# A change to a kernel

A Trainium2 kernel in raw Bass. Each change is traced through the code before it is run; then its result is given, and at the end why.

## The inputs

From the reference program:

~~~python
D_MODEL = 1024
BATCH = 1
SEQ = 256
DEPTH = 1
MEM_LEN = 256
CONV_CH = D_MODEL
CONV_K = 31
DIFF_HEADS = D_MODEL // 128
DIFF_HEAD_DIM = 64
DIFF_V_DIM = 2 * DIFF_HEAD_DIM
DIFF_WIDTH = DIFF_HEADS * DIFF_V_DIM
X_HEADS = 4
X_HEAD_DIM = D_MODEL // X_HEADS
X_WIDTH = X_HEADS * X_HEAD_DIM
N_BRANCH = 3
Q_BLOCK = 128
IN_SIZES = (
    2 * CONV_CH,
    CONV_CH,
    DIFF_WIDTH,
    DIFF_WIDTH,
    DIFF_WIDTH,
    DIFF_WIDTH,
    X_WIDTH,
    X_WIDTH,
    N_BRANCH * D_MODEL,
)
IN_COLS = sum(IN_SIZES)
IN_SPLITS = tuple(int(c) for c in np.cumsum(IN_SIZES)[:-1])
D_MIX = D_MODEL
SB_HEADS = 8
SB_HEAD_DIM = 64
D_SB = SB_HEADS * SB_HEAD_DIM
D_RG = D_MIX - D_SB
RG_BLOCKS = 8
RG_BLOCK_DIM = D_RG // RG_BLOCKS
CONV_WIDTH = 4
RG_C = 8.0
D_IN_PROJ = 3 * D_SB + 2 * D_RG
PEER_HEADS = 8
PEER_N_KEYS = 128
PEER_N_EXPERTS = PEER_N_KEYS * PEER_N_KEYS
PEER_D_KEY = 256
PEER_HALF = PEER_D_KEY // 2
PEER_TOPK = 16
TOKEN_CHUNK = 128
EPS = 1e-6
def setup_inputs(seed=0):
    out = dict(first_inputs(seed))
    for name, value in second_inputs(seed + 1).items():
        if name != "x":
            out[name + "_2"] = value
    return out
def setup_inputs(seed=0):
    import zlib
    import numpy as np
    out = dict(_drawn_inputs(seed))
    spreads = {}
    factors = {'mem_norm_g': 7.937,
     'conv_dw_b': 3.051,
     'conv_ln_g': 2.833,
     'conv_ln_b': 5.416,
     'diff_qn_g': 2.732,
     'diff_kn_g': 2.849,
     'lambda_q2': 200.0,
     'x_qn_g': 8.0,
     'x_kn_g': 8.0,
     'q_norm_2': 5.853,
     'k_norm_2': 5.684,
     'rg_b_a_2': 37.653,
     'rg_b_x_2': 23.326,
     'out_norm_sb_2': 12.649,
     'out_norm_rg_2': 13.187,
     'norm_ffn_2': 12.388,
     'lambda_q1': 3.922,
     'diff_subln_g': 3.641}
    for name, (base, spread) in spreads.items():
        noise = np.random.default_rng([zlib.crc32(name.encode()), seed]).standard_normal(out[name].shape)
        drawn = base * np.exp(spread * noise) if base else spread * noise
        out[name] = __import__('jax').numpy.asarray(drawn.astype(out[name].dtype))
    for name, factor in factors.items():
        out[name] = (out[name] * factor).astype(out[name].dtype)
    return out
~~~

## The kernel

This version passes the check below. Parts that the changes do not touch are left out, as marked.

~~~python
from contextlib import ExitStack
from functools import partial
from itertools import chain
import concourse.bass as bass
from concourse import mybir
P = 128
F32 = mybir.dt.float32
F32R = mybir.dt.float32r
U32 = mybir.dt.uint32
ALU = mybir.AluOpType
ACT = mybir.ActivationFunctionType
AX = mybir.AxisListType.X
LN = "natural_log"
LN_EXP, EXP_TANH = "natural_log_exp_and_others", "exp_and_others"
SQRT, GELU_TANH = "sqrt_and_others", "gelu_apprx_tanh_and_others"
T = 256
TT = T // P
D = 1024
KT = D // P
SLOT = 512
PIECE = 256
PIECES = SLOT // PIECE
# ... lines 23 to 36 left out
PEER_KEYS = 128
PEER_TOPK = 16
PEER_SIDES = 2 * PEER_HEADS
# ... lines 40 to 51 left out
VECTOR_AT = {}
# ... lines 53 to 55 left out
class Marks:
# ... lines 57 to 59 left out
    def sem(self, kind):
        if kind not in self.sems:
            self.sems[kind] = self.semaphore(kind)
        return self.sems[kind]
    def mark(self, kind, key=None, *others, by=1):
        value = self.values[kind] = self.values.get(kind, 0) + by
        for name in (("#" + kind, value), (kind, key), *others):
            self.names[name] = kind, value
        return self.sem(kind), by
# ... lines 69 to 73 left out
class Ring:
# ... lines 75 to 77 left out
    def take(self, use, place=None):
        i = self.n % len(self.buffers) if place is None else place
        self.n = i + 1
        self.place[use], self.prior[use], self.holder[i] = i, self.holder[i], use
        return self.buffers[i]
    def ap(self, use):
        return self.buffers[self.place[use]]
    def free(self, use):
        prior = self.prior[use]
        return None if prior is None else (self.name + " free", prior)
# ... lines 88 to 109 left out
    slots, slot = [], {}
# ... lines 111 to 149 left out
    for p, (s, part) in enumerate(pieces):
        s.pieces.append(p)
    return slots, slot, pieces
def build(nc, known, x, mem, vectors, weights, rg_w_a, rg_w_x, norm_ffn, sub_keys_t, experts,
          out):
    with ExitStack() as ctx:
# ... lines 156 to 160 left out
        mark, now, at = marks.mark, marks.now, marks.at
# ... lines 162 to 170 left out
        work = Ring("work", [work_two[:, 0:4 * T], work_one[:, :], work_two[:, 4 * T:8 * T]])
        probs = Ring("probs", [sb(f"probs{i}", [2, 384]) for i in range(2)])
        probs_t = Ring("probs_t", [early_small[:, 640 + i * 512:1152 + i * 512] for i in range(2)])
        ident, ones, ones64, later = (sb(n, [P]) for n in (
# ... lines 175 to 181 left out
            return [sb(f"{name}_{part}", [KT, columns], F32R, space) for part in ("hi", "lo")]
# ... lines 183 to 189 left out
        banks = Ring("bank", [psum(f"bank{i}", 512) for i in range(2)])
# ... lines 191 to 194 left out
        def tiles4(ap):
            return ap.rearrange("p (j t) -> p j t", j=4)
        def flat(ap):
            return ap.rearrange("p k t -> p (k t)")
        def v(name, i=0, n=1):
            first = VECTOR_AT[name][0]
# ... lines 201 to 215 left out
        inv_rms = {name: (cols(2 * TT).rearrange("p (h t) -> p h t", h=2), cols(TT))
# ... lines 217 to 235 left out
        y_tm, x_res, h3 = tm(big[3]), tm(big[5]), tm(big[3])
# ... lines 237 to 239 left out
        keys = big[7][:, :].rearrange("p (s n) -> p s n", s=PEER_SIDES)
# ... lines 241 to 243 left out
        drive, geluT = (tiles4(big[4][:, i * 4 * T:(i + 1) * 4 * T]) for i in range(2))
# ... lines 245 to 250 left out
        SB_GROUPS = {"A": (0, (0, 1, 2, 3)), "B0": (1, (0, 1)), "B1": (1, (2, 3))}
        scores = {(t, i): half_of(flat(conv_acc[:, :, :]).rearrange("p (h n) -> p h n", h=16),
# ... lines 253 to 256 left out
        top_i = small[:, 32:64].bitcast(U32).rearrange("p (s k) -> p s k", s=2)
        top_f = small[:, 64:96].rearrange("p (s k) -> p s k", s=2)
# ... lines 259 to 261 left out
        place_f = [small[:, 192 + 16 * i:208 + 16 * i] for i in range(2)]
# ... lines 263 to 267 left out
        expert = [sel[:, t * 128:(t + 1) * 128].bitcast(U32) for t in range(TT)]
# ... lines 269 to 273 left out
        slots, slot, pieces = weight_slots()
# ... lines 275 to 278 left out
        for use, place in (("x", 0), ("mem", 1), ("diff", 1), ("xg", 1), ("conv", 0), ("y", 1),
                           ("b2", 0), ("mix", 1), ("h3", 0)):
            pairs.take(use, place)
        for use in ("x sq0", "x sq1", "lambda", "th0", "th1", "mem sq0", "mem sq1", "q0", "k0",
                    "q1", "k1", "xq0", "xq1", "xk0", "xk1", "dn0", "dn1", "dg0", "dg1", "xg0",
                    "xg1", "mean", "var0", "var1", "rs", "z0", "z1", "cg0", "cg1", "xp0", "xp1",
                    "cp0", "cp1", "b2 sq0", "b2 sq1", "q2", "k2", "sbA", "sbB0", "mix rg",
                    "sbB1", "mix sA", "mix sB"):
            work.take(use)
        for use in (*(f"d{h}" for h in range(DIFF_HEADS)), *(f"x{h}" for h in range(X_HEADS))):
            probs.take(use)
            probs_t.take(use)
        HEAD_NORMS = {}
# ... lines 292 to 303 left out
        FIRST_UNDER = slot["pq1"].pieces[0]
# ... lines 305 to 325 left out
        heads = [(t, h) for i in range(4) for t in range(TT) for h in (2 * i, 2 * i + 1)]
        picks = [(t, h * PEER_TOPK + j) for t, h in heads for j in range(PEER_TOPK)]
# ... lines 328 to 331 left out
        for g in range(ALL_PICKS):
            UV.take(g)
        HALVED = (ALL_PICKS - 2, ALL_PICKS - 1)
        LAST = ALL_PICKS - 1
        final_sum = {t: max(g for g in range(LAST) if picks[g][0] == t) for t in range(TT)}
        half_rows = experts.rearrange("n (h d) -> (n h) d", h=2)
# ... lines 338 to 343 stand in the diff
        b2_scales, b2_inv = (work.ap("b2 sq1")[:, i * SLOT:i * SLOT + T] for i in range(2))
        b2_inv4 = b2_inv.unsqueeze(1).to_broadcast([P, 4, T])
        def pe(e):
            W = Reached(at)
            def products(s, part):
                unit = units.ap(s.name)
                in_hi, in_lo = pairs.ap(s.pair)
                p = s.pieces[part]
                for wait in W(("lo", p if p else "first half"),
# ... lines 353 to 360 left out
                for a, b in tiles:
                    if s.token_major:
                        k, here, to = (s.order[part * KT // PIECES + a], slice(b * P, (b + 1) * P),
# ... lines 364 to 367 left out
                    else:
                        k, here, to = (s.order[b], slice(a * P, (a + 1) * P),
# ... lines 370 to 373 left out
                    first, final = k == s.order[0], k == s.order[-1]
                    for wait in W(("in_lo", s.pair, k), ("lo", p) if k >= KT // 2 else None):
# ... lines 376 to 518 left out
            def sb_logits(g, place):
                t, some = SB_GROUPS[g]
                unit = units.take(f"sb{g}", place)
                here = slice(t * P, (t + 1) * P)
# ... lines 523 to 554 left out
            def sb_values(g):
                t, some = SB_GROUPS[g]
# ... lines 557 to 584 left out
            def mix_sums(t):
# ... lines 586 to 592 left out
                for wait in W(("added up", "mix rg"), ("added up", name),
# ... lines 594 to 598 left out
            def by_tile(s, part, t, out, ready, first, final, done=()):
                in_hi, in_lo = pairs.ap(s.pair)
                here = slice(t * P, (t + 1) * P)
                w_hi, w_lo = (by_tokens(w) for w in split.ap(s.pieces[part]))
                for wait in W(("lo", s.pieces[part]), ready):
# ... lines 604 to 625 left out
            def turn_tile(t, place):
                name = f"h3 turn{t}"
                unit = units.take(name, place)
                for wait in W(("x2", t), units.free(name), ("ident", None)):
                    e.wait_ge(*wait)
                for half in range(2):
                    for k in range(4 * half, 4 * half + 4):
                        m = e.transpose(unit[:, k * P:(k + 1) * P],
                                        x_res[:, t, k * P:(k + 1) * P], ident[:, :])
                    m.then_inc(*mark("turned", ("h3", t, half)))
            def first_queries(part, t):
                name = ("first queries", t)
                if part == 0:
                    banks.take(name)
                    for wait in W(banks.free(name)):
                        e.wait_ge(*wait)
                by_tile(slot["pq0"], part, t, banks.ap(name)[:, :], ("in_lo", "h3", (part, t)),
# ... lines 643 to 665 stand in the diff
                    units.take(("y", t), t)
                unit = units.ap(("y", t))
                for wait in W(("diag", g), ("row", g) if g in HALVED else None,
                              units.free(("y", t)) if first else None):
                    e.wait_ge(*wait)
                for half in range(2):
                    m = e.matmul(unit[:, half * 512:(half + 1) * 512], diag_places[g % 12],
                                 UV.ap(g)[:, D + half * 512:D + (half + 1) * 512],
                                 start=first, stop=g == final_sum[t])
# ... lines 675 to 741 left out
            mix_out("rg", 0, 0, 1)
            sb_values("A")
            mix_out("rg", 0, 1, 2)
# ... lines 745 to 748 left out
            sb_values("B1")
            mix_out("sb", 1, 0)
            mix_out("rg", 1, 0)
            mix_sums(1)
            mix_out("rg", 1, 1)
            turn_tile(0, 1)
# ... lines 755 to 764 stand in the diff
            score(0, [1])
            for g in range(LAST):
                add_value(g)
                i, at_pick = under(g)
                if i and at_pick == 4:
                    units.take(f"pq{i}", 2)
                    groups = products(slot[f"pq{i}"], 0)
                if i and at_pick == 22:
                    groups = products(slot[f"pq{i}"], 1)
# ... lines 774 to 777 left out
                if i and at_pick == 37:
                    score(i)
        def act(e):
            W = Reached(at)
            held = [None]
            def table(*sets):
                if held[0] not in sets:
                    e.preload_act_table_set(sets[0])
                    held[0] = sets[0]
            def hi(p):
                if p < PIECES_ALL:
                    before_it = split.prior[p]
                    for wait in W(("loaded", p),
                                  None if before_it is None else ("piece", before_it)):
                        e.wait_ge(*wait)
                    e.copy(split.ap(p)[0][:, :, :], raw.ap(p)[:, :, :]).then_inc(*mark("hi", p))
            def first_hi(half):
# ... lines 795 to 797 left out
                e.copy(split.ap(0)[0][:, k, :], w_raw[0][:, k, :]).then_inc(
# ... lines 799 to 804 left out
            def inverse_rms(name, src, ready):
                halves, ss = inv_rms[name]
                junk = work.ap(f"{name} sq1")
                for half in range(2):
                    c = slice(half * SLOT, (half + 1) * SLOT)
                    for wait in W(ready(half), work.free(f"{name} sq1"), ("const", None)):
# ... lines 811 to 813 left out
                i.then_inc(*mark("squares", name, ("work free", f"{name} sq1")))
# ... lines 815 to 817 left out
                e.activation(ss, ss, ACT.Sqrt, bias=EPS6, scale=1.0 / D).then_inc(
                    *mark("root", name))
            def scale_tokens(name, dst, src):
                for half in range(2):
# ... lines 822 to 824 left out
                    e.activation(dst[:, 1, c], src[:, 1, c], ACT.Copy,
                                 scale=inv_rms[name][1][:, 1:2]).then_inc(
                        *mark("scaled_act", (name, half), ("scaled", name, half, 1)))
            def turn_input(pair, gain=None, ahead_of=(None, None), halves=range(2)):
                in_hi = pairs.ap(pair)[0]
                for half in halves:
# ... lines 831 to 833 left out
                    for bank in range(2):
# ... lines 835 to 843 left out
                        else:
                            for j in range(2):
                                to = (2 * bank + j) * T
                                e.activation(in_hi[:, k0 + j, :], unit[:, to:to + T], ACT.Copy,
                                             scale=v(gain, k0 + j)).then_inc(
# ... lines 849 to 876 left out
            def head_copy_by_tokens(name):
# ... lines 878 to 880 left out
                if name in ("q2", "k2"):
                    for wait in W(("inverse", "b2")):
                        e.wait_ge(*wait)
                    for t in range(TT):
                        a = e.activation(dst[:, t, :], tm(units.ap(name))[:, t, :], ACT.Copy,
                                         scale=inv_rms["b2"][1][:, t:t + 1])
# ... lines 887 to 906 left out
            def head_roots_by_tokens(name):
# ... lines 908 to 912 left out
                e.activation(head_rms, head_rms, ACT.Ln, bias=EPS6,
                             scale=1.0 / HEAD_NORMS[name][3]).then_inc(*mark("ln", name))
# ... lines 915 to 918 left out
            def head_gains(name):
# ... lines 920 to 923 left out
                for j in range(per_head):
                    a = e.activation(dst[:, j:4:per_head, :], unit[:, j:4:per_head, :], ACT.Copy,
                                     scale=gain[:, j:j + 1])
                a.then_inc(*mark("gained", name, ("normed", name),
                                ("unit free", name + " turn")))
            def log_mean(name, n, mean_over):
# ... lines 930 to 933 left out
                e.activation(sq[:, 0:n], unit[:, 0:n], ACT.Ln, bias=EPS6,
                             scale=1.0 / mean_over).then_inc(
# ... lines 936 to 1018 left out
            def half_tanh(name):
# ... lines 1020 to 1022 left out
                e.activation(work.ap(name)[:, :], units.ap(name)[:, :], ACT.Tanh,
                             scale=0.5).then_inc(*mark("tanh", name))
            def conv_silu(half):
# ... lines 1026 to 1028 left out
                e.activation(tiles4(work.ap(f"z{half}")[:, :]), half_of(conv_acc, half), ACT.Tanh,
                             scale=2.0).then_inc(*mark("tanh", f"z{half}"))
# ... lines 1031 to 1046 left out
            def sb_attended(g):
                t, some = SB_GROUPS[g]
                here = slice(t * P, (t + 1) * P)
# ... lines 1050 to 1068 left out
            def mix_root(t):
# ... lines 1070 to 1074 left out
                e.activation(dst, src, ACT.Sqrt, bias=EPS6, scale=1.0 / D_SB).then_inc(
                    *mark("root", f"mix{t}", ("bank free", f"mix sums{t}")))
            def tile_squares(t):
# ... lines 1078 to 1080 left out
                e.activation(h3[:, t, :], x_res[:, t, :], ACT.Square, accum_out=ss).then_inc(
                    *mark("squares", ("h3", t)))
            def tile_root(t):
                ss = inv_rms["h3"][1][:, t:t + 1]
                table(SQRT)
                for wait in W(("squares", ("h3", t))):
                    e.wait_ge(*wait)
                e.activation(ss, ss, ACT.Sqrt, bias=EPS6, scale=1.0 / D).then_inc(
                    *mark("root", ("h3", t)))
            def turned_tile(t):
                here, unit = slice(t * P, (t + 1) * P), units.ap(f"h3 turn{t}")
                for half in range(2):
                    for wait in W(("turned", ("h3", t, half)), pairs.free("h3")):
                        e.wait_ge(*wait)
                    for k in range(4 * half, 4 * half + 4):
                        a = e.activation(pairs.ap("h3")[0][:, k, here], unit[:, k * P:(k + 1) * P],
# ... lines 1097 to 1131 stand in the diff
                for wait in W(("lowest", head)):
                    e.wait_ge(*wait)
                e.activation(weight[t][:, h * PEER_TOPK:(h + 1) * PEER_TOPK], best, ACT.Exp,
                             bias=lowest[t][:, h:h + 1],
                             accum_out=total[t][:, h:h + 1]).then_inc(*mark("pick_exps", head))
            def spread_value(g):
                t, n = picks[g]
                here = coef[t][:, n:n + 1]
                table(GELU_TANH)
                for wait in W(("dot", g)):
                    e.wait_ge(*wait)
                e.activation(here, here, ACT.Gelu_apprx_tanh).then_inc(*mark("gelu", g))
# ... lines 1144 to 1148 left out
                e.activation(diag_places[g % 12], ident[:, :], ACT.Copy, scale=here).then_inc(
# ... lines 1150 to 1157 left out
            for wait in W(("pool consts", None), ("ident", None)):
                e.wait_ge(*wait)
            e.copy(ident_r[:, :], ident[:, :])
            e.copy(mask_r[:, :], mask).then_inc(*mark("mask_r"))
# ... lines 1162 to 1168 left out
            e.activation(rg_u, rg_u, ACT.Exp, scale=-1.0).then_inc(*mark("lam_exp"))
            for s in slots[:4]:
                ahead(s)
                if s.name[:2] == "ub":
# ... lines 1173 to 1176 left out
                    e.activation(work.ap(f"th{i}")[:, :], units.ap(s.name)[:, :], ACT.Tanh,
                                 scale=0.5).then_inc(
# ... lines 1179 to 1247 left out
            e.activation(work.ap("mean")[:, 0:T], units.ap("mean")[:, 0:T], ACT.Copy,
                         scale=1.0 / D).then_inc(*mark("mean", None, ("unit free", "mean")))
# ... lines 1250 to 1261 left out
            e.activation(rs, units.ap("variance")[:, 0:T], ACT.Ln, bias=EPS5,
                         scale=1.0 / D).then_inc(*mark("ln", "rs", ("unit free", "variance")))
# ... lines 1264 to 1304 left out
            e.activation(inv_rms["b2"][1], inv_rms["b2"][1], ACT.Sqrt, bias=EPS6,
                         scale=1.0 / D).then_inc(*mark("root", "b2"))
            for wait in W(("inverse", "b2"), ("squares", "b2")):
                e.wait_ge(*wait)
            for t in range(TT):
                a = e.activation(b2_scales[:, t * P:(t + 1) * P], ident[:, :], ACT.Copy,
                                 scale=inv_rms["b2"][1][:, t:t + 1])
            a.then_inc(*mark("token scales"))
            def piece(name, part):
                return slot[name].pieces[part]
# ... lines 1315 to 1351 left out
            for wait in W(("g2 scaled", None)):
                e.wait_ge(*wait)
            e.activation(geluT, geluT, ACT.Gelu_apprx_tanh).then_inc(*mark("rg_gelu"))
# ... lines 1355 to 1358 left out
            for wait in W(("slot", "v2"), ("inverse", "b2")):
                e.wait_ge(*wait)
            for t in range(TT):
                a = e.activation(v2_tm[:, t, :], tm(units.ap("v2"))[:, t, :], ACT.Copy,
                                 scale=inv_rms["b2"][1][:, t:t + 1])
# ... lines 1364 to 1373 left out
            hi(piece("w1", 1))
# ... lines 1375 to 1379 left out
            mix_squares("mix sB", mixed[:, 0:4, P:T], [("attended", "sbB1")])
            mix_root(1)
            tile_squares(0)
            hi(piece("pq0", 0))
            turned_tile(0)
            hi(piece("pq0", 1))
# ... lines 1386 to 1404 stand in the diff
                if i and i > 1 and at_pick == 1:
                    hi(piece(f"pq{i}", 0))
                if i and at_pick == 18:
                    hi(piece(f"pq{i}", 1))
                if i and at_pick == 36:
# ... lines 1410 to 1418 left out
        def dve(e):
# ... lines 1420 to 1422 left out
            def lo(p):
                if p < PIECES_ALL:
                    hi_part, lo_part = split.ap(p)
                    for wait in W(("hi", p)):
                        e.wait_ge(*wait)
                    e.tensor_tensor(lo_part[:, :, :], raw.ap(p)[:, :, :],
                                    hi_part[:, :, :].bitcast(F32), ALU.subtract).then_inc(
                        *mark("lo", p))
            def first_lo(half):
                k = slice(half * KT // 2, (half + 1) * KT // 2)
                hi_part, lo_part = split.ap(0)
                for wait in W(("hi", 0 if half else "first half")):
                    e.wait_ge(*wait)
                e.tensor_tensor(lo_part[:, k, :], w_raw[0][:, k, :], hi_part[:, k, :].bitcast(F32),
                                ALU.subtract).then_inc(*mark("lo", 0 if half else "first half"))
# ... lines 1438 to 1531 left out
            def scale_slot(name, dst, kind, *done):
                for wait in W(("slot", name), ("b2 inv", None)):
                    e.wait_ge(*wait)
                e.tensor_tensor(dst, tiles4(units.ap(name)[:, :]), b2_inv4, ALU.mult).then_inc(
                    *mark(kind, name, ("unit free", name), *done))
# ... lines 1537 to 1592 left out
                e.tensor_scalar(top, top, -1.0, None, ALU.mult).then_inc(*mark("tops", name))
# ... lines 1594 to 1624 left out
                e.tensor_scalar(top, top, -1.0, None, ALU.mult).then_inc(*mark("tops", name))
# ... lines 1626 to 1673 left out
            def branch(name, i, which):
                gates, part = columns_of(merge[which], i), columns_of(y_tm, i)
                unit = tm(units.ap(f"{name}{i}"))
                first = name == "dp"
# ... lines 1678 to 1718 left out
            def mix_inverse(t):
                here = mix_inv[:, 3:4] if t else mix_inv[:, 0:3]
# ... lines 1721 to 1723 left out
            def add_out(half, t):
                name = f"{half}{t} out"
                by = (rg_inv if half == "rg" else sb_inv)[t]
                for wait in W(("out", half, t), ("mix inverse", t if half == "sb" else 0),
# ... lines 1728 to 1733 left out
            def turned_tile(t):
                in_hi, in_lo = pairs.ap("h3")
                here, name = slice(t * P, (t + 1) * P), f"h3 turn{t}"
                for half in range(2):
                    for wait in W(("in_hi", ("h3", t, half))):
                        e.wait_ge(*wait)
                    some = range(4 * half, 4 * half + 4)
                    for k in some:
                        i = e.scalar_tensor_tensor(
                            out=in_lo[:, k, here], in0=units.ap(name)[:, k * P:(k + 1) * P],
                            scalar=ffn_gain_cm[:, k:k + 1], in1=in_hi[:, k, here].bitcast(F32),
                            op0=ALU.mult, op1=ALU.subtract)
                    i.then_inc(*mark("in_lo", None, ("in_lo", "h3", (half, t)),
                                     *([("in_lo", "h3", k) for k in some] if t else []),
                                     *([("unit free", name)] if half else [])))
            def tile_inverse(t):
                ss = inv_rms["h3"][1][:, t:t + 1]
                for wait in W(("root", ("h3", t))):
                    e.wait_ge(*wait)
                e.reciprocal(ss, ss).then_inc(*mark("inverse", ("h3", t)))
            def normed_tile(t):
                for wait in W(("inverse", ("h3", t)), ("ffn gain", None)):
                    e.wait_ge(*wait)
                e.scalar_tensor_tensor(
                    out=h3[:, t, :], in0=x_res[:, t, :], scalar=inv_rms["h3"][1][:, t:t + 1],
                    in1=ffn_gain, op0=ALU.mult, op1=ALU.mult).then_inc(*mark("h3", t))
            def top(values, out_s, out_i, eights, *ready):
                for n in eights:
                    c = slice(8 * n, 8 * n + 8)
                    for wait in W(now("choose") if "choose" in marks.values else ("sq", "mix sB"), *ready):
                        e.wait_ge(*wait)
                    if n:
                        e.match_replace(values, out_s[:, 0:8], values, -3.0e38).then_inc(
                            *mark("choose"))
                        for wait in W(now("choose")):
                            e.wait_ge(*wait)
                    e.max(out_s[:, c], values).then_inc(*mark("choose"))
                    for wait in W(now("choose")):
                        e.wait_ge(*wait)
                    e.max_index(out_i[:, c], out_s[:, c], values).then_inc(*mark("choose"))
            def choose(head, eights=(0, 1)):
                t, h = heads[head]
                side_n = 8 * (eights[-1] + 1)
                some = slice(8 * eights[0], side_n)
                n = 8 * len(eights)
                sums = cand[:, 0:side_n * side_n]
# ... lines 1780 to 1795 stand in the diff
                for wait in W(now("choose")):
                    e.wait_ge(*wait)
                if eights[-1]:
                    e.tensor_scalar(lowest[t][:, h:h + 1], best[:, 0:1], -1.0, None,
                                    ALU.mult).then_inc(*mark("choose", None, ("lowest", head)))
                for side, (op, by) in enumerate((
                        (ALU.logical_shift_right, side_n.bit_length() - 1),
                        (ALU.bitwise_and, side_n - 1))):
                    e.tensor_scalar(part_i[side][:, some], pos[:, some], by, None, op).then_inc(
                        *mark("choose"))
                    for wait in W(now("choose")):
                        e.wait_ge(*wait)
                    e.tensor_copy(part_f[:, side, some], part_i[side][:, some]).then_inc(
                        *mark("choose"))
                yield
                for wait in W(now("choose")):
                    e.wait_ge(*wait)
                grid = [P, n, side_n]
                for side in range(2):
                    e.tensor_tensor(both[:, side],
                                    iota16[:, 0:side_n].unsqueeze(1).to_broadcast(grid),
                                    part_f[:, side, some].unsqueeze(2).to_broadcast(grid),
                                    ALU.is_equal).then_inc(*mark("choose"))
                    yield
                for wait in W(now("choose")):
                    e.wait_ge(*wait)
                for side in range(2):
                    e.tensor_tensor(both[:, side], both[:, side],
                                    top_f[:, side, 0:side_n].unsqueeze(1).to_broadcast(grid),
                                    ALU.mult).then_inc(*mark("choose"))
                    yield
                for wait in W(now("choose")):
                    e.wait_ge(*wait)
                for side in range(2):
                    e.tensor_reduce(place_f[side][:, some], both[:, side], AX, ALU.add).then_inc(
                        *mark("choose"))
                    yield
# ... lines 1833 to 1841 stand in the diff
                    n = len(HALVED)
                    e.scalar_tensor_tensor(out=row_f, in0=place_f[0][:, -n:],
                                           scalar=float(PEER_KEYS), in1=place_f[1][:, -n:],
                                           op0=ALU.mult, op1=ALU.add).then_inc(*mark("choose"))
                    for wait in W(now("choose")):
                        e.wait_ge(*wait)
                    e.scalar_tensor_tensor(out=half_row[0], in0=row_f, scalar=1.0, in1=row_f,
                                           op0=ALU.mult, op1=ALU.add)
                    e.scalar_tensor_tensor(out=half_row[1], in0=row_f, scalar=2.0,
                                           in1=ones[:, 0:n], op0=ALU.mult, op1=ALU.add).then_inc(
                        *mark("choose", None, ("half rows", None)))
                if eights[-1]:
                    for wait in W(("pick_exps", head)):
# ... lines 1855 to 1857 left out
            def dot_product(g):
                t, n = picks[g]
                row_u = UV.ap(g)[:, 0:D]
                for wait in W(("row u" if g in HALVED else "row", g), ("h3", t)):
# ... lines 1862 to 1865 left out
            def weigh(g):
                t, n = picks[g]
                h = n // PEER_TOPK
                here = coef[t][:, n:n + 1]
                for wait in W(("gelu", g), ("chosen", g // PEER_TOPK)):
# ... lines 1871 to 2071 left out
            e.reciprocal(ss, ss).then_inc(*mark("inverse", "b2"))
            def piece(name, part):
                return slot[name].pieces[part]
# ... lines 2075 to 2080 left out
            for k in range(RG_WIDTH):
                for j in range(RG_TILES):
                    tap, src = v("conv_w_2", j * RG_WIDTH + k), xr[:, j, k:k + T]
                    done = [("xc", j)] if k == RG_WIDTH - 1 else []
                    for wait in W(*([("rg tap", j, k - 1)] if k else
# ... lines 2086 to 2093 left out
                    s.then_inc(*mark("rg_tap", None, ("rg tap", j, k), *done))
# ... lines 2095 to 2098 left out
            lo(piece("g2", 1))
# ... lines 2100 to 2106 left out
            e.tensor_scalar(gate_r, gate_r, -1.0, 0.0, ALU.mult, ALU.max).then_inc(*mark("rest"))
            head_squares_by_tokens("k2")
            for wait in W(("gates", 1)):
                e.wait_ge(*wait)
            e.scalar_tensor_tensor(out=drive, in0=gate_i, scalar=1.0, in1=xc, op0=ALU.add,
                                   op1=ALU.mult).then_inc(*mark("rg_step", None, ("rg mix", None)))
# ... lines 2113 to 2118 stand in the diff
                                   op1=ALU.mult).then_inc(*mark("rg_step"))
            e.wait_ge(*at(now("rg_step"))[1:])
            for j in range(RG_TILES):
# ... lines 2122 to 2128 stand in the diff
            e.tensor_tensor(half_of(mixed, 1), half_of(mixed, 1), geluT, ALU.mult).then_inc(
                *mark("rg out"))
            lo(piece("w0", 0))
            mix_lo(4, rg_gain, slice(0, T), "rg")
            sb_log_weights("A")
            sb_log_weights("B0")
            sb_suffix("A")
            lo(piece("w1", 0))
            sb_suffix("B0")
            sb_log_weights("B1")
            lo(piece("w0", 1))
            mix_lo(0, sb_gain, slice(0, P), "sA")
            sb_suffix("B1")
            lo(piece("w1", 1))
            mix_inverse(0)
            mix_lo(0, sb_gain, slice(P, T), "sB")
            add_out("rg", 0)
            mix_inverse(1)
            add_out("sb", 0)
# ... lines 2148 to 2164 stand in the diff
                    steps = choose(choose_at[g])
# ... lines 2166 to 2171 stand in the diff
                    add_values(0)
                i, at_pick = under(g)
                if g == 8:
                    normed_tile(1)
                if i and i > 1 and at_pick == 3:
                    lo(piece(f"pq{i}", 0))
                if i and at_pick == 19:
                    lo(piece(f"pq{i}", 1))
# ... lines 2180 to 2183 left out
        def pool(e):
# ... lines 2185 to 2205 left out
            def add_up(name, n):
                a = work.ap(name)
                for wait in W(("sq", name)):
                    e.wait_ge(*wait)
                e.tensor_tensor(a[:, 0:2 * n], a[:, 0:2 * n], a[:, 2 * n:4 * n],
                                ALU.add).then_inc(*mark("pool_step"))
                e.wait_ge(*at(now("pool_step"))[1:])
                e.tensor_tensor(a[:, 0:n], a[:, 0:n], a[:, n:2 * n], ALU.add).then_inc(
# ... lines 2214 to 2220 stand in the diff
                    out=UV.ap(g), out_offset=None, in_=experts,
                    in_offset=bass.IndirectOffsetOnAxis(ap=expert[t][:, n:n + 1], axis=0)
                    ).then_inc(*mark(f"gather{g % len(rows)}", None, ("row", g), by=16))
            def gather_half(g, half):
                i = HALVED.index(g)
                for wait in W(("half rows", None), UV.free(g)):
# ... lines 2227 to 2232 left out
            e.memset(ident[:, :], 0.0).then_inc(*mark("pool_step"))
# ... lines 2234 to 2350 left out
~~~

## The check

Each version is built for the chip and then run in the instruction-level simulator with its race detector on. The run must end, and the outputs must be finite and agree with the reference within bounds. A version can fail by a data race, a semaphore race, a deadlock, NaN or inf, wrong values, a read of memory that it has not written, or a refusal by the build. The simulator fills memory that was never written with NaN and refuses most reads of bytes that still belong to an earlier tile. The race detector takes semaphore waits and drains, with what follows from them, as order. Queue order serves between TensorE's matmuls and transposes, except in the row-tile case below; on another engine it does not order a compute instruction's write after an earlier compute instruction's read, whatever the distance. It also counts as data races, when nothing orders them, two engines on one PSUM bank and 32-partition quadrant, reads included; two matmuls from different row tiles of one tiling mode into one bank and quadrant; and two Pool instructions in which different Q7 cores both read or both write the same 16 partitions, the cores being counted from each operand's start partition. A wait on an engine's compute instruction covers its earlier compute instructions. Most reads of SBUF or PSUM bytes last written under another tensor's name are refused, padding included.

## Change 1, to the kernel above

~~~diff
--- before.py
+++ after.py
@@ -338,6 +338,8 @@
         queries, queries_free = tiles4(work_one[:, :]), ("work free", work.holder[1])
         choose_at = {0: 1, 8: 2, 20: 3,
                      **{PEER_TOPK * (head - 2) + 6: head for head in range(4, len(heads))}}
+        def parts_of(i, t):
+            return (slice(0, 2), slice(2, 4)) if (i, t) == (0, 0) else (slice(0, 4),)
         def under(g):
             i = g // GROUP + 1
             return (i, g % GROUP) if i < 4 else (None, None)
@@ -643,23 +645,27 @@
                         part == 0, part == 1, [("slot", ("pq0", t))] if part else ())
             def turn_queries(t):
                 bank = banks.take(("turn queries", t))
-                for wait in W(("queries_tm", t), banks.free(("turn queries", t)), ("ident", None)):
-                    e.wait_ge(*wait)
-                for j in range(4):
-                    m = e.transpose(bank[:, j * P:(j + 1) * P], queries[:, j, t * P:(t + 1) * P],
-                                    ident[:, :])
-                m.then_inc(*mark("queries_turned", t))
+                for n, part in enumerate(parts_of(0, t)):
+                    for wait in W(("queries_tm", (t, n)), banks.free(("turn queries", t)),
+                                  ("ident", None)):
+                        e.wait_ge(*wait)
+                    for j in range(part.start, part.stop):
+                        m = e.transpose(bank[:, j * P:(j + 1) * P],
+                                        queries[:, j, t * P:(t + 1) * P], ident[:, :])
+                    m.then_inc(*mark("queries_turned", (t, n)))
             def score(i, tiles=range(TT)):
                 for t in tiles:
                     bank = banks.take(("score", i, t))
-                    for wait in W(("queries", (i, t)), ("keys", None),
-                                  banks.free(("score", i, t))):
-                        e.wait_ge(*wait)
-                    for j in range(4):
-                        m = e.matmul(bank[:, j * P:(j + 1) * P],
-                                     queries[:, j, t * P:(t + 1) * P], keys[:, 4 * i + j, :],
-                                     start=True, stop=True)
-                    m.then_inc(*mark("side_scores", (i, t), *([("scored", i)] if t else [])))
+                    for n, part in enumerate(parts_of(i, t)):
+                        for wait in W(("queries", (i, t, n)), ("keys", None),
+                                      banks.free(("score", i, t))):
+                            e.wait_ge(*wait)
+                        for j in range(part.start, part.stop):
+                            m = e.matmul(bank[:, j * P:(j + 1) * P],
+                                         queries[:, j, t * P:(t + 1) * P], keys[:, 4 * i + j, :],
+                                         start=True, stop=True)
+                        m.then_inc(*mark("side_scores", (i, t, n),
+                                         *([("scored", i)] if t else [])))
             def add_value(g):
                 t, first = picks[g][0], g == first_pick[picks[g][0]]
                 if first:
@@ -755,10 +761,10 @@
             mix_out("sb", 0, 1, 0)
             mix_out("sb", 1, 1)
             first_queries(0, 0)
-            turn_tile(1, 2)
             first_queries(1, 0)
             turn_queries(0)
             score(0, [0])
+            turn_tile(1, 2)
             first_queries(0, 1)
             first_queries(1, 1)
             turn_queries(1)
@@ -1097,35 +1103,41 @@
                                          ACT.Copy, scale=ffn_gain_cm[:, k:k + 1])
                     a.then_inc(*mark("in_hi", ("h3", t, half)))
             def first_queries_copy(t):
-                here = queries[:, :, t * P:(t + 1) * P]
                 for wait in W(("slot", ("pq0", t)), queries_free):
                     e.wait_ge(*wait)
-                e.copy(here, tiles4(banks.ap(("first queries", t))[:, :])).then_inc(
-                    *mark("queries_tm", t, ("bank free", ("first queries", t))))
+                for n, part in enumerate(parts_of(0, t)):
+                    e.copy(queries[:, part, t * P:(t + 1) * P],
+                           tiles4(banks.ap(("first queries", t))[:, :])[:, part, :]).then_inc(
+                        *mark("queries_tm", (t, n),
+                              *([("bank free", ("first queries", t))] if part.stop == 4 else [])))
             def turned_queries_copy(t):
-                here = queries[:, :, t * P:(t + 1) * P]
-                for wait in W(("queries_turned", t)):
-                    e.wait_ge(*wait)
-                e.copy(here, tiles4(banks.ap(("turn queries", t))[:, :])).then_inc(
-                    *mark("queries", (0, t), ("bank free", ("turn queries", t))))
+                for n, part in enumerate(parts_of(0, t)):
+                    for wait in W(("queries_turned", (t, n))):
+                        e.wait_ge(*wait)
+                    e.copy(queries[:, part, t * P:(t + 1) * P],
+                           tiles4(banks.ap(("turn queries", t))[:, :])[:, part, :]).then_inc(
+                        *mark("queries", (0, t, n),
+                              *([("bank free", ("turn queries", t))] if part.stop == 4 else [])))
             def score_copies(i, tiles=range(TT)):
                 for t in tiles:
-                    for wait in W(("side_scores", (i, t)), ("inverse", ("h3", t)),
-                                  ("rg out", None) if i == 0 else ("h3", 1),
-                                  ("chosen", heads.index((t, 2 * i - 3))) if i >= 2 else None):
-                        e.wait_ge(*wait)
-                    e.activation(scores[t, i],
-                                 banks.ap(("score", i, t))[:, :].rearrange(
-                                     "p (s n) -> p s n", s=4), ACT.Copy,
-                                 scale=inv_rms["h3"][1][:, t:t + 1]).then_inc(
-                        *mark("side_ready", (i, t), ("bank free", ("score", i, t))))
+                    for n, part in enumerate(parts_of(i, t)):
+                        for wait in W(("side_scores", (i, t, n)), ("inverse", ("h3", t)),
+                                      ("rg out", None) if i == 0 else ("h3", 1),
+                                      ("chosen", heads.index((t, 2 * i - 3))) if i >= 2 else None):
+                            e.wait_ge(*wait)
+                        e.activation(scores[t, i][:, part, :],
+                                     banks.ap(("score", i, t))[:, :].rearrange(
+                                         "p (s n) -> p s n", s=4)[:, part, :], ACT.Copy,
+                                     scale=inv_rms["h3"][1][:, t:t + 1]).then_inc(
+                            *mark("side_ready", (i, t, n),
+                                  *([("bank free", ("score", i, t))] if part.stop == 4 else [])))
             def queries_copy(i):
                 for t in range(TT):
                     c = slice(t * P, (t + 1) * P)
                     for wait in W(("slot", f"pq{i}"), ("scored", i - 1)):
                         e.wait_ge(*wait)
                     e.copy(queries[:, :, c], tiles4(units.ap(f"pq{i}")[:, :])[:, :, c]).then_inc(
-                        *mark("queries", (i, t), *([("unit free", f"pq{i}")] if t else [])))
+                        *mark("queries", (i, t, 0), *([("unit free", f"pq{i}")] if t else [])))
             def choose_exp(head):
                 t, h = heads[head]
                 table(EXP_TANH, LN_EXP)
@@ -1386,19 +1398,20 @@
             tile_root(0)
             tile_squares(1)
             tile_root(1)
-            turned_tile(1)
             first_queries_copy(0)
             turned_queries_copy(0)
             score_copies(0, [0])
+            turned_tile(1)
+            choose_exp(0)
+            table(GELU_TANH)
             first_queries_copy(1)
             turned_queries_copy(1)
             score_copies(0, [1])
-            hi(FIRST_UNDER)
-            choose_exp(0)
-            table(GELU_TANH)
             exp_at = {5: 1, **{g + 9: head for g, head in choose_at.items() if g}}
             for g in range(ALL_PICKS):
                 spread_value(g)
+                if g == 0:
+                    hi(FIRST_UNDER)
                 if g in exp_at:
                     choose_exp(exp_at[g])
                 i, at_pick = under(g)
@@ -1780,16 +1793,26 @@
                 both = onehot[:, :, 0:n, 0:side_n]
                 for side in range(2):
                     top(scores[t, h // 2][:, 2 * (h % 2) + side, :], top_s[:, side, :],
-                        top_i[:, side, :], eights, ("side_ready", (h // 2, t)))
+                        top_i[:, side, :], eights,
+                        ("side_ready", (h // 2, t, h % 2 if (h // 2, t) == (0, 0) else 0)))
                     yield
                 for wait in W(now("choose")):
                     e.wait_ge(*wait)
-                e.tensor_copy(top_f[:, :, some], top_i[:, :, some]).then_inc(*mark("choose"))
+                e.tensor_copy(top_f[:, :, some], top_i[:, :, some]).then_inc(
+                    *mark("choose", None, ("tops", head)))
                 grid = [P, side_n, side_n]
                 e.tensor_tensor(sums.rearrange("p (i j) -> p i j", i=side_n),
                                 top_s[:, 0, 0:side_n].unsqueeze(2).to_broadcast(grid),
                                 top_s[:, 1, 0:side_n].unsqueeze(1).to_broadcast(grid),
                                 ALU.add).then_inc(*mark("choose"))
+                first_alone = head == 0 and eights == (0,)
+                if first_alone:
+                    for wait in W(("tops", head)):
+                        e.wait_ge(*wait)
+                    e.scalar_tensor_tensor(out=expert[t][:, 0:1], in0=top_f[:, 0, 0:1],
+                                           scalar=float(PEER_KEYS), in1=top_f[:, 1, 0:1],
+                                           op0=ALU.mult, op1=ALU.add).then_inc(
+                        *mark("choose", None, ("picked first", head)))
                 yield
                 top(sums, best, pos, eights)
                 yield
@@ -1833,9 +1856,10 @@
                 for wait in W(now("choose")):
                     e.wait_ge(*wait)
                 first = h * PEER_TOPK
-                e.scalar_tensor_tensor(out=expert[t][:, first + some.start:first + some.stop],
-                                       in0=place_f[0][:, some], scalar=float(PEER_KEYS),
-                                       in1=place_f[1][:, some], op0=ALU.mult, op1=ALU.add
+                left = slice(1, some.stop) if first_alone else some
+                e.scalar_tensor_tensor(out=expert[t][:, first + left.start:first + left.stop],
+                                       in0=place_f[0][:, left], scalar=float(PEER_KEYS),
+                                       in1=place_f[1][:, left], op0=ALU.mult, op1=ALU.add
                                        ).then_inc(*mark("choose", None, *(
                                            ("picked", head, n) for n in eights)))
                 if head == len(heads) - 1:
@@ -2113,6 +2137,7 @@
             lo(piece("v2", 0))
             head_scale_by_tokens("q2")
             head_scale_by_tokens("k2")
+            scale_slot("g2", geluT, "scaled slot", ("g2 scaled", None), ("work free", "b2 sq1"))
             for wait in W(("rg mix", None), ("root", "rest")):
                 e.wait_ge(*wait)
             e.scalar_tensor_tensor(out=drive, in0=drive, scalar=0.5, in1=gate_r, op0=ALU.mult,
@@ -2122,7 +2147,6 @@
                 s = e.tensor_tensor_scan(mixed[:, 4 + j, :], decay[:, j, :], drive[:, j, :], 0.0,
                                          ALU.mult, ALU.add)
             s.then_inc(*mark("scan"))
-            scale_slot("g2", geluT, "scaled slot", ("g2 scaled", None), ("work free", "b2 sq1"))
             lo(piece("v2", 1))
             for wait in W(("rg_gelu", None), ("scan", None)):
                 e.wait_ge(*wait)
@@ -2148,17 +2172,16 @@
             add_out("rg", 1)
             lo(piece("pq0", 0))
             turned_tile(0)
+            lo(piece("pq0", 1))
             add_out("sb", 1)
-            lo(piece("pq0", 1))
             tile_inverse(0)
             tile_inverse(1)
-            turned_tile(1)
             for _ in choose(0, (0,)):
                 pass
             normed_tile(0)
+            turned_tile(1)
             for _ in choose(0, (1,)):
                 pass
-            lo(FIRST_UNDER)
             dot_product(0)
             for g in range(ALL_PICKS):
                 if g in choose_at:
@@ -2166,6 +2189,8 @@
                 if g < LAST and g != LAST - 3:
                     dot_product(g + 1)
                 weigh(g)
+                if g == 1:
+                    lo(FIRST_UNDER)
                 if g == LAST - 3:
                     dot_product(g + 1)
                 if g == final_pick[0] + 4:
@@ -2214,7 +2239,8 @@
                     *mark("added up", name))
             def gather(g):
                 t, n = picks[g]
-                for wait in W(("picked", g // PEER_TOPK, g % PEER_TOPK // 8),
+                for wait in W(("picked", g // PEER_TOPK, g % PEER_TOPK // 8) if g else
+                              ("picked first", 0),
                               UV.free(g) if g >= len(rows) else ROW_FREE[g]):
                     e.wait_ge(*wait)
                 e.indirect_dma_start(
~~~

### Trace

1. The hunks in order.
- `parts_of`: new helper. It gives two parts, `slice(0, 2)` and `slice(2, 4)`, for `(0, 0)` and one part `slice(0, 4)` otherwise.
- PE `turn_queries`, `score`: loop over parts, all parts into one bank of the ring `banks`. Keys become `(t, n)` and `(i, t, n)`.
- PE order: `turn_tile(1, 2)` moves behind `score(0, [0])`.
- ACT `first_queries_copy`, `turned_queries_copy`, `score_copies`: one copy per part, with "bank free" on the last part. `queries_copy` gets key `(i, t, 0)`.
- ACT order: `turned_tile(1)`, `choose_exp(0)` and `hi(FIRST_UNDER)` move.
- DVE `choose`: new `side_ready` key, the alias `("tops", head)`, an early write of `expert[t][:, 0:1]`, and `left`.
- DVE: `scale_slot("g2", ...)` moves earlier.
- DVE order: `lo(pq0, 1)` moves before `add_out("sb", 1)`, `turned_tile(1)` moves later, and `lo(FIRST_UNDER)` moves into the loop at g == 1.
- Pool `gather(0)` waits on `("picked first", 0)`.

2. First queries bank, t = 0. `by_tile` marks `("slot", ("pq0", 0))` only on part 1, after all its matmuls. ACT waits on that mark before both copies, so PE has finished with that bank. The ring has two banks: "first queries 0" takes place a, "turn queries 0" takes the other place b, and "score 0 0" takes a again. Do the PE transposes into b collide with ACT's second copy out of a? They are different banks, so they do not. The transposes read `queries[:, 0:2, 0:128]` while ACT writes `queries[:, 2:4, 0:128]`, which are disjoint SBUF bytes.

3. Turn queries bank, t = 0, run by hand.
- PE, n = 0: waits `("queries_tm", (0, 0))`, transposes j = 0, 1 into columns 0:256 of bank b, and marks `("queries_turned", (0, 0))`.
- PE, n = 1: waits `("queries_tm", (0, 1))`, `banks.free(...)` and `ident`, then transposes j = 2, 3 into columns 256:512 of the same bank b.
- ACT: copy n = 0, copy n = 1 of `first_queries_copy`. Then `turned_queries_copy` n = 0 waits only `("queries_turned", (0, 0))` and reads columns 0:256 of b on all 128 partitions.

`psum(f"bank{i}", 512)` is 512 fp32 columns, one 2 KiB bank. Is ACT's read of columns 0:256 ordered against PE's writes to columns 256:512? PE's n = 1 waits reach only ACT's second `first_queries_copy`, which precedes the read. The prior holder's "bank free" is earlier still. ACT's wait covers PE only up to transpose j = 1. `("queries_turned", (0, 1))` is waited for only before the second read. The two accesses have no order in either direction.

4. Does it matter that the columns differ? The Trainium skill, "PSUM — Partial Sum Buffer", states that two engines on one bank and quadrant collide whether they touch the same bytes or disjoint columns, and that PSUM must be guarded by bank and quadrant and not by address. The check counts this as a data race. The transposes j = 2, 3 are released by the ACT instruction directly ahead of the read, so the two also fall close together in time. This is a bank conflict on b.

5. Score bank, (0, 0). PE n = 0 waits `("queries", (0, 0, 0))` and "bank free" of "first queries 0", which is marked on the copy with `part.stop == 4`. PE n = 1 waits `("queries", (0, 0, 1))` and writes columns 256:512 of a. ACT `score_copies` n = 0 waits `("side_scores", (0, 0, 0))` and reads columns 0:256 of a. Its other waits are `("inverse", ("h3", 0))` and `("rg out", None)`, both DVE marks that do not depend on these matmuls. This is the same unordered pair a second time, later in the run. Each matmul has `start=True, stop=True`, so no accumulation is lost.

6. Single-part trips. For t = 1 and for i = 1 to 3 the only part is `slice(0, 4)`, n = 0, and "bank free" is marked because `part.stop == 4`. `score` waits `("queries", (i, t, 0))`, which `queries_copy` or `turned_queries_copy` produces. `choose` asks for `(0, 0, 0)` at head 0 (t = 0, h = 0), `(0, 0, 1)` at head 1 (h = 1), and `(h // 2, t, 0)` elsewhere. Every key has a producer. Head 1 reads sides 2 and 3, which is part 1.

7. Can the new order deadlock up to the pick loop? PE `first_queries(0, 0)` and `(1, 0)` need `("in_lo", "h3", (part, 0))` from DVE `turned_tile(0)` and `lo(pq0, 1)`. ACT's `hi(pq0, 1)` stands before the moved block. PE `turn_tile(1, 2)` needs `("x2", 1)`, whose marking line is left out; `add_out("sb", 1)` precedes `choose` on DVE. ACT `turned_tile(1)` follows `score_copies(0, [0])`. DVE `choose(0, (0,))` needs `side_ready (0, 0, 0)`, and `("sq", "mix sB")`, which ACT issues earlier. DVE `turned_tile(1)` then needs ACT's `in_hi`, which is issued before `choose_exp(0)`. `choose_exp(0)` waits on `("lowest", 0)`, marked in `choose(0, (1,))` after DVE `turned_tile(1)`. ACT `first_queries_copy(1)` needs PE `first_queries(1, 1)`, which needs only that `in_lo`. The printed waits form no cycle here.

8. `hi(FIRST_UNDER)` follows `spread_value(0)` and waits for a prior piece that PE releases; those `by_tile` lines are left out. DVE `lo(FIRST_UNDER)` follows `weigh(1)`, which needs `("gelu", 1)`, issued on ACT after the `hi`. PE first uses the piece at `at_pick == 4`. The order is consistent.

9. The early pick. `expert[0][:, 0:1] = top_f[:, 0, 0] * 128 + top_f[:, 1, 0]` waits on `("tops", 0)`, the copy that writes `top_f[:, :, 0:8]`. The largest sum is first plus first, at position 0, so the value equals the old pick 0 except on ties. The operands are SBUF with the same output type as the existing instruction. The later write uses `left = slice(1, 8)`, so it leaves alone the column that `gather(0)` reads. For `eights == (1,)`, `first_alone` is false and `left` is `slice(8, 16)`.

10. `scale_slot("g2", geluT, ...)` writes the second half of `big[4]`, while `drive` is the first half. It keeps its waits on `("slot", "g2")` and `("b2 inv", None)`. `lo(piece("g2", 1))` is still earlier on DVE. The lines that show earlier users of the `geluT` bytes are left out.

11. Weighing. The printed lines show no deadlock, no missing key and no illegal operand. Step 3 is certain on every schedule, since no wait orders transposes j = 2, 3 against ACT's read of the same bank, and it is met first. Step 5 repeats it afterwards. The forecast is a data race, reported as a PSUM bank conflict between TensorE and ScalarE on the "turn queries" bank of tile 0.

Verdict before the run: it fails with a data race (chance of passing: 4 in 100).

### Result

The version failed with a data race.

~~~text
PsumBankConflict: PSUM bank conflict (core 0): Activation READ(bank1) and the earlier PE WRITE(bank1) both use PSUM bank 7, partitions 0-31, and nothing orders them: the earlier instruction is PE instruction #3023 and engine Activation is only synchronized with PE instructions through #3021.
Prior Instruction I-3352 :  PE Matmult out=[dt.float32@bank1_set+384:[[512, 128], [1, 128]]] in=[dt.float32@ident_set:[[128, 128], [1, 128]], dt.float32@work_one_set+768:[[1024, 128], [1, 128]]] start_tensor_calc=True stop_tensor_calc=True is_transpose=True tile_size=(128, 128) tile_position=(0, 0)  update:S[queries_turned]++1
Current Instruction I-5291 : ACT TensorCopy wait:S[queries_turned]>=1 out=[dt.float32@work_one_set:[[1024, 128], [256, 2], [1, 128]]] in=[dt.float32@bank1_set:[[512, 128], [1, 256]]]  update:S[queries]++1
~~~

## Trying a fix

Step 3: PE #3023 writes `bank1_set+384` while ACT's half-copy knows PE only through #3021 (`queries_turned>=1`). Step 5 repeats it in `score_copies`. Both reads must await the bank's last part. `("tops", head)`, marked twice for head 0, likely needs distinct names as well.

~~~diff
--- before.py
+++ after.py
@@ -1113,5 +1113,5 @@
             def turned_queries_copy(t):
                 for n, part in enumerate(parts_of(0, t)):
-                    for wait in W(("queries_turned", (t, n))):
+                    for wait in W(("queries_turned", (t, len(parts_of(0, t)) - 1))):
                         e.wait_ge(*wait)
                     e.copy(queries[:, part, t * P:(t + 1) * P],
@@ -1122,5 +1122,6 @@
                 for t in tiles:
                     for n, part in enumerate(parts_of(i, t)):
-                        for wait in W(("side_scores", (i, t, n)), ("inverse", ("h3", t)),
+                        for wait in W(("side_scores", (i, t, len(parts_of(i, t)) - 1)),
+                                      ("inverse", ("h3", t)),
                                       ("rg out", None) if i == 0 else ("h3", 1),
                                       ("chosen", heads.index((t, 2 * i - 3))) if i >= 2 else None):
@@ -1800,5 +1801,5 @@
                     e.wait_ge(*wait)
                 e.tensor_copy(top_f[:, :, some], top_i[:, :, some]).then_inc(
-                    *mark("choose", None, ("tops", head)))
+                    *mark("choose", None, ("tops", head, eights[0])))
                 grid = [P, side_n, side_n]
                 e.tensor_tensor(sums.rearrange("p (i j) -> p i j", i=side_n),
@@ -1808,5 +1809,5 @@
                 first_alone = head == 0 and eights == (0,)
                 if first_alone:
-                    for wait in W(("tops", head)):
+                    for wait in W(("tops", head, eights[0])):
                         e.wait_ge(*wait)
                     e.scalar_tensor_tensor(out=expert[t][:, 0:1], in0=top_f[:, 0, 0:1],
~~~

Both ACT reads now follow every PE write to their bank. PE's second part needs only ACT copies issued earlier, so no cycle arises. Split copies and the early pick remain. Separate "tops" names stop the first `choose` of head 0 from waiting on its second, if names resolve to the last mark. The main remaining risk is the earlier `scale_slot("g2")`, whose `geluT` bytes have left-out users. Chance of passing: 80 in 100.

The patched version passed the check.

The run confirms that ACT's waits for the last part cure both bank conflicts; it was not run on a chip. It does not show that renaming "tops" was needed, a guess at left-out lines. "needs only ACT copies" is inexact: `ident` and `keys` are awaited too. PE's second part no longer overlaps ACT's first copy; taking a bank per part in `turn_queries` and `score` would be another way, so "must await" is too strict.

## Why change 1 failed

The deciding rule is in the Trainium skill, "PSUM — Partial Sum Buffer": two engines on one bank and quadrant collide even at disjoint columns. Before the change, one mark followed all four transposes, and one all four matmuls, and ACT waited for it before reading the bank.

On a chip, an overlap raises `PSUM_COLLISION` and can return wrong reads (not run).

The trace in hindsight. The forecast was right, by the right cause. Steps 3 and 4 decided it, and they hold. Step 5's conflict on the score bank was not reached in the failing run; the patched version closes it with the same kind of wait. Steps 7, 8 and 10 rested on left-out lines. Step 9 takes `("tops", 0)` for the first copy without noting that head 0 marks this name twice; which mark the wait took, and so whether it could deadlock, rests on left-out lines too. The patched version keeps those orderings and, with that name split, the early pick of step 9, and the check finds no deadlock, race or wrong value there.

To carry over. When a PE write into PSUM and its evacuation are split into parts so that they overlap, check that the parts have separate banks or quadrants, or that a wait orders each read against the other parts' writes to that bank and quadrant, either way round. Disjoint columns of one bank and quadrant still collide.
